# A change to a kernel

A Trainium2 kernel in raw Bass. Each change is traced through the code before it is run; then its result is given, and at the end why.

## The inputs

From the reference program:

~~~python
D_MODEL = 1024
BATCH = 1
SEQ = 1024
DEPTH = 1
HEAD_DIM = 64
SWA_Q_HEADS = 8
SWA_KV_HEADS = 2
SWA_GROUP = SWA_Q_HEADS // SWA_KV_HEADS
WINDOW = 128
FOX_HEADS = 4
MLA_HEADS = 4
MLA_Q_RANK = 256
MLA_KV_RANK = 128
MLA_NOPE_DIM = 64
MLA_ROPE_DIM = 32
MLA_V_DIM = 64
ROPE_THETA = 10000.0
REL_BUCKETS = 32
REL_MAX_DIST = 128
D_FF = 2816
CONV_WIDTH = 3
Q_BLOCK = 128
EPS = 1e-6
NEG_INF = -1e30
SWA_WIDTH = SWA_Q_HEADS * HEAD_DIM
FOX_WIDTH = FOX_HEADS * HEAD_DIM
MLA_WIDTH = MLA_HEADS * MLA_V_DIM
MIX_WIDTH = SWA_WIDTH + FOX_WIDTH + MLA_WIDTH
SWA_COLS = (SWA_Q_HEADS + 2 * SWA_KV_HEADS) * HEAD_DIM
FOX_COLS = 3 * FOX_HEADS * HEAD_DIM + FOX_HEADS
MLA_COLS = MLA_Q_RANK + MLA_KV_RANK + MLA_ROPE_DIM
IN_COLS = SWA_COLS + FOX_COLS + MLA_COLS
MLA_QK_DIM = MLA_NOPE_DIM + MLA_ROPE_DIM
GRID_W = 64
CTX_LEN = 256
N_HEADS = 8
N_KV_HEADS = 2
GQA_GROUP = N_HEADS // N_KV_HEADS
ATT_WIDTH = N_HEADS * HEAD_DIM
KV_WIDTH = N_KV_HEADS * HEAD_DIM
CONV_GROUPS = 8
def setup_inputs(seed=0):
    out = dict(first_inputs(seed))
    for name, value in second_inputs(seed + 1).items():
        if name != "x":
            out[name + "_2"] = value
    return out
def setup_inputs(seed=0):
    import zlib
    import numpy as np
    out = dict(_drawn_inputs(seed))
    spreads = {}
    factors = {'swa_sinks': 7.949,
     'conv_b': 3.275,
     'ctx_2': 6.707,
     'c_ctx_2': 3.308,
     'b_ada_2': 7.706,
     'sink_2': 8.0,
     'g_ffn_2': 5.123}
    for name, (base, spread) in spreads.items():
        noise = np.random.default_rng([zlib.crc32(name.encode()), seed]).standard_normal(out[name].shape)
        drawn = base * np.exp(spread * noise) if base else spread * noise
        out[name] = __import__('jax').numpy.asarray(drawn.astype(out[name].dtype))
    for name, factor in factors.items():
        out[name] = (out[name] * factor).astype(out[name].dtype)
    return out
~~~

## The kernel

This version passes the check below. Parts that the changes do not touch are left out, as marked.

~~~python
import math
from contextlib import ExitStack
import numpy as np
import concourse.bass as bass
from concourse import mybir
F32 = mybir.dt.float32
F32R = mybir.dt.float32r
BF16 = mybir.dt.bfloat16
U32 = mybir.dt.uint32
ALU = mybir.AluOpType
ACT = mybir.ActivationFunctionType
AX_X = mybir.AxisListType.X
P = 128
S = 1024
# ... lines 15 to 27 left out
NE = 16
CAP = 2 * S // NE
# ... lines 30 to 44 left out
for _n, _w in (("ident", P), ("causal", P), ("left", P), ("mean", P), ("swap16", QK), ("swap32", P), ("flip", P), ("slot", 1)):
# ... lines 46 to 48 left out
def bass_two_blocks(nc, T):
    with ExitStack() as ctx:
        def sem(name):
            return ctx.enter_context(nc.semaphore(name))
        def split_views(*parts):
            out, at = [], 0
            with ExitStack() as early:
                for name, kb, shape in parts:
                    if kb * 256 > at:
                        early.enter_context(nc.sbuf_tensor(f"before_{name}", [P, kb * 256 - at], F32))
# ... lines 59 to 72 left out
        arena = [ctx.enter_context(nc.sbuf_tensor(f"arena{i}", [P, n], F32)) for i, n in enumerate((96 * 256, 104 * 256))]
        cols = ctx.enter_context(nc.sbuf_tensor("cols", [P, NCOLS], F32))
        const = ctx.enter_context(nc.sbuf_tensor("const", [P, NCONST], F32))
        tiny = ctx.enter_context(nc.sbuf_tensor("tiny", [P, 480], F32))
        maskbf = ctx.enter_context(nc.sbuf_tensor("maskbf", [P, 3, P], BF16))
        ps = ctx.enter_context(nc.psum_tensor("ps", [P, 8, 512], F32))
        def view(kb, n):
            at = int(kb * 256)
            a = int(kb >= 96)
            return arena[a][:, at - a * 96 * 256:at - a * 96 * 256 + n]
# ... lines 83 to 90 left out
        def banks(b, n):
            return ps[:, b:b + (n + 511) // 512, :].rearrange("p a b -> p (a b)")[:, 0:n]
# ... lines 93 to 95 left out
        KH = view3(96, CH, S)
        xT = view3(96, KT, S)
        wv = view3(64, KT, 384)
        VH = view3(128, NT, 512)
        swaq = view3(144, 4, S)
        swak = view(160, S)
        swav = view3(164, NT, 128)
        swab = view3(168, SWA_H, 256)
        mflip = view3(184, SWA_H, 256)
        sq = [view(176, S), view(180, S)]
        ssq = view(184, S)
        rstdB = view(188, S)
        probs = [view(176, S), view(180, S)]
        probsT = [view(184, S), view(188, S)]
        cq = view3(176, 2, S)
        ckv = view(184, S)
        krope = view(188, S)
        rope1 = view3(192, 2, S)
        qs = [view3(192 + 4 * b, 8, P) for b in range(2)]
        qh = [view(192 + 4 * b, S) for b in range(2)]
        flog = view(8, S)
        ftmp = view(12, S)
        lat_sq = [view(144, S), view(148, S)]
        lat_ssq = view(152, S)
        lat_rstd = view(156, S)
        ropet = view(48, S)
        wuq = view3(3, 2, 4 * QK)
        wukv = view(6, 512)
        gsq = [view(160, 512), view(162, 512)]
        gsq_last = [view(164 + i, 256) for i in range(NT)]
        convm = view3(176, 4, S)
        late_probs = [view(64, S), view(68, S)]
        band = view(152, 320).bitcast(BF16)
        band_last = view(153.25, 256).bitcast(BF16)
        late_probsT = [view(72, S), view(76, S)]
        act = view3(128, FT, HALF)
        yT = view3(64, KT, HALF)
        zT = [view3(160, KT, HALF), yT]
        convy = [[view(80 + 4 * b + 2 * g, HALF) for g in range(2)] for b in range(2)]
        gelu = [view(88 + 2 * b, HALF) for b in range(2)]
        carry = view(92, 2 * FT * 2).rearrange("p (a b) -> p a b", b=2)
        adaA = [view(kb, 2 * D) for kb in (128, 136, 144, 152, 160, 168)]
        adaB = [view(32 + 4 * i, D) for i in range(8)]
        mod_sum = view(80, 3 * D)
        rowA = view(176, 2 * D)[0:2]
        ctxT, hcT = view3(80, KT, CTX), view3(168, KT, CTX)
        ctx_sq, ctx_ssq, ctx_rstd = [view(88, CTX), view(89, CTX)], view(93, CTX), view(94, CTX)
        q2 = view3(128, 4, S)
        k2 = view(144, S)
        v2 = view3(148, NT, 128)
        vT = view(152, S)
        kc = view(164, CTX)
        vc = view3(165, 2, 128)
        rope2 = view3(156, 2, S)
        ropet2 = view(168, S)
        convu = view(192, S)
        convo = view(196, S)
# ... lines 153 to 162 stand in the diff
        xs = [view(96, ROW), view(100.5, ROW)]
        sgate = view(114, S)
        actx = view(118, S)
        yx = [view(148, S), view(152, S)]
        gt2B = view(156, D)
        g_fin = view(160, D)
        silu_b = view3(64, KT, P)
        fin = [view(4 * i, D) for i in range(8)]
        last_rows = xs[0][:, 0:D]
        fsq = view(164, D)
        mod = tiny[:, 128:208].rearrange("p (a b) -> p a b", b=2)
        scT = tiny[:, 208:224].rearrange("p (k b) -> p k b", b=2)
        gsc = tiny[:, 224:248].rearrange("p (a b) -> p a b", b=8)
        sinkB = tiny[:, 248:264].rearrange("p (a b) -> p a b", b=8)
        epst = tiny[:, 264:265]
        nmax = tiny[:, 266:270]
        den = tiny[:, 270:274]
        rec = tiny[:, 278:282]
        vpad = tiny[:, 282:286]
# ... lines 182 to 188 stand in the diff
        idxu = tiny[:, 376:392].bitcast(U32)
        idxs = [tiny[:, 392 + b:393 + b].bitcast(U32) for b in range(2)]
        odxs = [tiny[:, 440 + b:441 + b].bitcast(U32) for b in range(2)]
        gslot = [tiny[:, 396 + b:397 + b] for b in range(2)]
        fss = tiny[:, 400:408]
        apad = tiny[:, 442:454]
        sden = tiny[:, 456:460]
        def sinkcol(layer, u):
            h = u // 2 + 4 * (u % 2)
            return sinkB[:, layer, h:h + 1]
        rms = [tiny[:, 420 + 8 * b:428 + 8 * b] for b in range(2)]
        gpad = tiny[:, 417:418]
        last_ss, last_rs = tiny[:, 416:417], tiny[:, 418:419]
        frs = tiny[:, 408:416]
        relb = view(192, 8)[0:32]
        onehot = view(193, 384)[0:32]
        extm = view(195, 384)[0:8]
        exts = view(197, 384)[0:8]
        ident = con("ident")
        identb, causalb, leftb = maskbf[:, 0, :], maskbf[:, 1, :], maskbf[:, 2, :]
        ext_d = nc.dram_tensor("bias_line", (8, 384), F32, kind="Internal")
        h_d = nc.dram_tensor("routed_rows", (S, ROW), F32, kind="Internal").ap()
        acc_d = nc.dram_tensor("residual_rows", (S, D), F32, kind="Internal").ap()
        par = sem("params_loaded")
        xld = sem("x_loaded")
        wl = [sem(f"slot{s}_loaded") for s in range(12)]
        s_ehi = sem("expert_weight_high_ready")
        s_elo = sem("expert_weight_low_ready")
        s_eu = sem("expert_weight_used")
        s_xhi = sem("columns_high_ready")
        s_thi = sem("gated_columns_high_ready")
        extra = sem("extra_loaded")
        s_bf = sem("masks_cast")
        s_sq = sem("square_done")
        s_add = sem("square_added")
        s_ssq = sem("squares_summed")
        s_stat = sem("sum_broadcast")
        s_md = sem("modulation_chunk_added")
        s_fn = sem("branch_input_normalised")
        s_rtp = sem("row_tile_transposed")
        s_rte = sem("row_tile_evacuated")
        s_rt = sem("root_done")
        s_dg = sem("inverse_root_on_diagonal")
        s_bc = sem("inverse_root_broadcast")
        s_rs = sem("inverse_root_ready")
        s_h = sem("normalised")
        s_hb = sem("shifted")
        s_zn = sem("branch_scaled")
        s_x = sem("residual_added")
        tps = sem("tile_half_computed")
        evv = sem("tile_evacuated_dve")
        eva = sem("tile_evacuated_act")
        vch = sem("dve_chain")
        ach = sem("act_chain")
        gch = sem("pool_chain")
        s_f = sem("forget_abs_ready")
# ... lines 245 to 306 left out
        s_aff = sem("affinity_done")
        s_tkst = [sem("rows_stored0"), sem("rows_stored1")]
        s_at = sem("affinity_transposed")
        s_pos = sem("positions_done")
# ... lines 311 to 339 left out
        NORM_AT = ([(sq, ssq, rstdB)] + [(lat_sq, lat_ssq, lat_rstd)] * 2 + [(sq, ssq, rstdB)] * 2 + [(sq, ssq, rstdB), (sq, ssq, rstdB[:, HALF:S])] * 2
                   + [(ctx_sq, ctx_ssq, ctx_rstd), (sq, ssq, rstdB), (sq, ssq, rstdB)] + [(late_probs, late_probsT[0], late_probsT[1]), (late_probs, late_probsT[0], late_probsT[1][:, HALF:S])])
        class Chain:
            def __init__(self, eng, s):
                self.eng, self.s, self.base, self.k = eng, s, 0, 0
            def mark(self, ins):
                ins.then_inc(self.s, 1)
                self.k += 1
            def need(self):
                self.eng.wait_ge(self.s, self.base + self.k)
            def link(self, ins):
                self.mark(ins)
                self.need()
# ... lines 353 to 378 left out
        def expert_items(e, last):
            turn = [(1, e), (2, e)] if last else [(1, e), (0, e + 1), (2, e)]
            return [(j * KT + k, 4 * n + k // 2, k % 2, ee) for j, (n, ee) in enumerate(turn) for k in range(KT)]
        @block.sync
        def _(sp):
# ... lines 384 to 386 left out
            sp.dma_start(sinkB[:, 0, :], T["swa_sinks"].to_broadcast([P, 8])).then_inc(par, 16)
            sp.dma_start(sinkB[:, 1, :], T["sink_2"].to_broadcast([P, 8])).then_inc(par, 16)
# ... lines 389 to 467 left out
            for g, src in enumerate(IN2):
# ... lines 469 to 497 left out
            sp.dma_start(gt2B, T["b_ada_2"][:, 5 * D:6 * D].to_broadcast([P, D])).then_inc(s_late, 16)
            sp.dma_start(g_fin, T["g_final_2"].rearrange("(a d) -> a d", a=1).to_broadcast([P, D])).then_inc(s_late, 16)
# ... lines 500 to 529 left out
        def _(pe):
            def keep_clock(n):
                for _ in range(n):
# ... lines 533 to 555 left out
            def turn(t, src, n=2):
                for h in range(2):
                    pe.wait_ge(evv if h == 0 else eva, t - n + 1)
                    for j in range(4):
                        i = pe.transpose(ps[:, 2 * (t % n) + h, j * P:(j + 1) * P], src(h, j), ident)
# ... lines 561 to 567 left out
            def units(g, now, before=None, probs=probs, probsT=probsT):
# ... lines 569 to 573 left out
                for u in range(8 if now else 2):
# ... lines 575 to 578 left out
                    if (now or u == 0) and group(w):
                        pe.wait_ge(s_exp, g + (w + 1))
                        after(s_pt, 0, w, 1)
                        for j in range(group(w)[1](w % 8) // P):
                            i = pe.transpose(ps[:, 4 + j // 4, (j % 4) * P:(j % 4 + 1) * P], probs[w % 2][:, j * P:(j + 1) * P], ident)
# ... lines 584 to 600 left out
            def columns(row, n, rows):
                pe.wait_ge(s_row, rows)
                for t in range(n):
                    m = pe.transpose(ps[:, 4, 2 * t:2 * t + 2], row[:, t * P:(t + 1) * P], ident[0:2, 0:2])
# ... lines 605 to 628 left out
            for t in range(13):
                w = P if t < 12 else QK
                pe.wait_ge(s_ilo, 1 + t + 1)
                for h in range(2):
                    tile_free(T_IN + t, h)
                    out, hs = ps[0:w, 2 * ((T_IN + t) % 2) + h, :], slice(h * HALF, (h + 1) * HALF)
                    for k in range(KT):
                        part = slice(k * w, (k + 1) * w)
                        pe.matmul(out, w_hi[:, t % 2, part], n_hi[:, k, hs], start=(k == 0), stop=False)
                        pe.matmul(out, w_hi[:, t % 2, part], n_lo[k][:, hs], start=False, stop=False)
                        m = pe.matmul(out, w_lo[:, t % 2, part], n_hi[:, k, hs], start=False, stop=(k == KT - 1))
# ... lines 640 to 888 left out
            units2(U_END - 8, att(NT - 1, -1, 0, NT - 1, 1), att(NT - 2, -1, 1, NT - 2, 0))
            units2(U_END, None, att(NT - 1, -1, 0, NT - 1, 1))
            pe.wait_ge(s_o, U_END)
            for k in range(4):
                turn(T_AT + k, lambda h, j: att2[:, 4 * h + j, k * P:(k + 1) * P], 4)
            pe.wait_ge(evv, T_OUT2)
            pe.wait_ge(eva, T_OUT2)
            pe.wait_ge(s_clo, 4)
            def output_part2(i, between={}):
                t, h, half = T_OUT2 + i // 2, i % 2, i // KT
                hs = slice(half * HALF, (half + 1) * HALF)
                pe.wait_ge(s_wlo, 2 * G_OUT2 + i + 1)
                tile_free(t, h)
                for k in range(KT):
                    if k in between:
                        between[k]()
                    hi, lo = (o_hi, o_lo) if k < 4 else (c_hi, c_lo)
                    m = passes(ps[:, 2 * (t % 2) + h, :], h, k, hi[:, k % 4, hs], lo[:, k % 4, hs], k == 0, k == KT - 1)
                m.then_inc(tps, 1)
            def row_turn(j):
                h, t = row_tile(j)
                src, bank = (hT if h else xT), (4 if j < 8 else 2 * (j % 2))
                if j < 8 or j >= 10:
                    pe.wait_ge(s_rte, j if j <= 8 else j - 1)
                for k in range(KT):
                    m = pe.transpose(ps[:, bank + k // 4, (k % 4) * P:(k % 4 + 1) * P], src[:, k, t * P:(t + 1) * P], ident)
                m.then_inc(s_rtp, 1)
            def logits(half):
                pe.wait_ge(s_late, 16)
                for k in range(KT):
                    pe.wait_ge(s_hb, (3 + half) * KT + k + 1)
                    m = pe.matmul(ps[0:NE, 7, :], wr[:, k, :], hT[:, k, half * HALF:(half + 1) * HALF], start=(k == 0), stop=(k == KT - 1))
                m.then_inc(s_lgT, 1)
            def logit_rows(half):
                pe.wait_ge(s_lgc, half + 1)
                for i in range(4):
                    t = 4 * half + i
                    m = pe.transpose(ps[:, 6, i * NE:(i + 1) * NE], lgT[:, t * P:(t + 1) * P], ident[0:NE, 0:NE])
                m.then_inc(s_lg, 1)
            for i in range(KT):
                output_part2(i)
            output_part2(KT, {4: lambda: mean(12)})
            output_part2(KT + 1, {2: lambda: spread(12)})
            for i in range(2):
                output_part2(KT + 2 + i, {1: lambda: row_turn(2 * i), 5: lambda: row_turn(2 * i + 1)})
            output_part2(KT + 4, {0: lambda: logits(0), 6: lambda: logit_rows(0)})
            output_part2(KT + 5, {5: lambda: row_turn(4)})
            output_part2(KT + 6, {1: lambda: row_turn(5), 5: lambda: row_turn(6)})
            output_part2(KT + 7, {1: lambda: row_turn(7)})
            mean(13)
            pe.wait_ge(evv, T_OUT2 + 8)
            pe.wait_ge(eva, T_OUT2 + 8)
            row_turn(8)
            row_turn(9)
            spread(13)
            logits(1)
            row_turn(10)
# ... lines 946 to 951 stand in the diff
            m.then_inc(s_at, 1)
            for j in range(12, 2 * NT):
                row_turn(j)
            pe.wait_ge(s_sb, 1)
            pe.wait_ge(s_rte, 2 * NT)
            for k in range(KT):
                if k % 2 == 0:
                    loaded("gate2", k // 2, 0)
                for c in range(2):
                    m = pe.matmul(ps[:, 2 + c, :], silu_b[:, k, :], slot[k // 2][:, (k % 2) * D + c * 512:(k % 2) * D + (c + 1) * 512],
                                  start=(k == 0), stop=(k == KT - 1))
            m.then_inc(s_g2, 1)
            pe.wait_ge(s_pos, 1)
            for e in range(NE):
                if e >= 2:
                    pe.wait_ge(s_cnt, e - 1)
                for c in range(2):
                    b = 4 + 2 * (e % 2) + c
                    m = pe.matmul(ps[:, b, :], identb[0:NE, e:e + 1].to_broadcast([NE, P]), posbf[:, c * 512:(c + 1) * 512], start=True, stop=True)
                m.then_inc(s_pb, 1)
            pe.wait_ge(s_cnt, NE)
            pe.wait_ge(s_g2e, 1)
            def item(n, k, hi, lo, bank):
                r = k % RING
                pe.wait_ge(s_elo, n + 1)
                for c in range(2):
                    w, out = slice(c * 512, (c + 1) * 512), ps[:, bank + c, :]
                    pe.matmul(out, hi[:, k, :], e_hi[:, r, w], start=(k == 0), stop=False)
                    pe.matmul(out, lo[:, k, :], e_hi[:, r, w], start=False, stop=False)
                    m = pe.matmul(out, hi[:, k, :], e_lo[:, r, w], start=False, stop=(k == KT - 1))
                m.then_inc(s_eu, 1)
            def turn_rows(e, b):
                pe.wait_ge(s_gat[b], 8 * e + (16 - 8 * b))
                for k in range(KT):
                    m = pe.transpose(ps[:, 4 + k // 4, (k % 4) * P:(k % 4 + 1) * P], xs[b][:, k * P:(k + 1) * P], ident)
                m.then_inc(s_xt, 1)
            def gate(n, b, ks):
                for k in ks:
                    item(n + k, k, x_hi[:, b], x_lo[:, b], 0)
            def expert(e, b, last=False):
                if not last:
                    turn_rows(e + 1, 1 - b)
                for k in range(KT):
                    item(expert_item(e, k), k, x_hi[:, b], x_lo[:, b], 2)
                if not last:
                    pe.wait_ge(s_xe, e + 2)
                    pe.wait_ge(s_sg, e + 1)
                    gate(expert_item(e, KT), 1 - b, range(4))
                pe.wait_ge(s_ga, e + 1)
                for k in range(KT):
                    m = pe.transpose(ps[:, 4 + k // 4, (k % 4) * P:(k % 4 + 1) * P], actx[:, k * P:(k + 1) * P], ident)
                m.then_inc(s_at2, 1)
                if not last:
                    gate(expert_item(e, KT), 1 - b, range(4, KT))
                pe.wait_ge(s_ae, e + 1)
                pe.wait_ge(s_ys, e + 1)
# ... lines 1008 to 1018 left out
        def _(act_e):
            ac = Chain(act_e, ach)
            sqn = [0, 0]
            def squares(i, src, ready, between={}):
                sqs, sm, _ = NORM_AT[i]
# ... lines 1024 to 1037 left out
            def spread(i):
                act_e.wait_ge(s_bc, i + 1)
                act_e.activation(NORM_AT[i][2][:, 0:NORM_N[i]], banks(NORM_PS[i], NORM_N[i]), ACT.Copy).then_inc(s_rs, 1)
# ... lines 1041 to 1063 left out
            act_e.activation(rowA, banks(0, 2 * D)[0:2], ACT.Copy).then_inc(s_row, 1)
# ... lines 1065 to 1104 left out
            ac.link(act_e.activation(ftmp[0:4], ftmp[0:4], ACT.Exp, scale=-1.0))
# ... lines 1106 to 1115 left out
            def exps(n, g, cols_of, src, probs=probs, layer=None):
                for u in range(n):
# ... lines 1118 to 1123 left out
                    if layer is not None:
                        act_e.activation(probs[u % 2][:, 0:w], probs[u % 2][:, 0:w], ACT.Exp, bias=nmax[:, c:c + 1], scale=-1.0, accum_out=den[:, c:c + 1]).then_inc(s_exp, 1)
# ... lines 1126 to 1128 left out
                    act_e.activation(probs[u % 2][:, 0:w], src(u), ACT.Exp, bias=nmax[:, c:c + 1], accum_out=den[:, c:c + 1]).then_inc(s_exp, 1)
# ... lines 1130 to 1136 left out
            for j in range(2):
                c, w = groups[j]
                with act_e.Fori(0, CH // 2) as m:
                    exps(8, m * 8 + (U_DENSE + 32 * j), lambda u: (u + 1) * P, lambda u: banks(2 * (u % 2), (u + 1) * P))
                    act_e.wait_ge(s_o, U_DENSE + 32 * j)
                    for i in range(2):
                        act_e.activation(gsq[i][:, 0:w], mixed[:, bass.ds(2 * m + i, 1), c:c + w].rearrange("p a c -> p (a c)"), ACT.Square,
                                         accum_out=gss[:, bass.ds(2 * m + i, 1), j:j + 1].rearrange("p a c -> p (a c)"))
            c, w = groups[2]
            for i in range(NT):
                act_e.wait_ge(s_o, U_ATT2 - NT + i + 1)
                ac.mark(act_e.activation(gsq_last[i], mixed[:, i, c:c + w], ACT.Square, accum_out=gss[:, i, 2:3]))
# ... lines 1149 to 1158 left out
            ac.need()
            for j, (c, w) in enumerate(groups):
# ... lines 1161 to 1164 left out
            for k in range(KT):
                g = T_MT + k
                act_e.wait_ge(tps, 2 * g + 2)
                act_e.activation(m_hi[:, :, k * HALF:(k + 1) * HALF], banks(2 * (g % 4), S).rearrange("p (a b) -> p a b", a=2), ACT.Copy, scale=col("group", k)).then_inc(eva, 1)
# ... lines 1169 to 1308 left out
            for k in range(4):
                g = T_AT + k
                act_e.wait_ge(tps, 2 * g + 2)
                act_e.activation(o_hi[:, k, :], banks(2 * (g % 4), S), ACT.Copy).then_inc(eva, 1)
# ... lines 1313 to 1321 left out
            def router_exp(half):
                act_e.wait_ge(s_rm, half + 1)
                act_e.activation(aff[:, 4 * half:4 * half + 4, :], aff[:, 4 * half:4 * half + 4, :], ACT.Exp).then_inc(s_re, 1)
            def row_out(j):
# ... lines 1326 to 1329 left out
                if h:
                    act_e.wait_ge(s_aff, j // 8 + 1)
                    act_e.activation(tok[j % 2][:, D:ROW], aff[:, t, :], ACT.Copy)
                act_e.activation(tok[j % 2][:, 0:D], banks(4 if j < 8 else 2 * (j % 2), D), ACT.Copy).then_inc(s_rte, 1)
# ... lines 1334 to 1355 left out
            def columns(e, b):
                act_e.wait_ge(s_xt, e + 1)
                act_e.activation(x_hi[:, b].rearrange("p a b -> p (a b)"), banks(4, D), ACT.Copy).then_inc(s_xhi, 1)
            def silu(e, used):
# ... lines 1360 to 1362 left out
                act_e.activation(sgate, banks(0, D), ACT.Silu).then_inc(s_sg, 1)
# ... lines 1364 to 1368 left out
            def expert(e, b, last=False):
                for i, sl, a, ee in expert_items(e, last):
# ... lines 1371 to 1376 left out
                    if i == (KT + 4 if last else 2 * KT):
                        act_e.wait_ge(s_at2, e + 1)
                        act_e.activation(t_hi.rearrange("p a b -> p (a b)"), banks(4, D), ACT.Copy).then_inc(s_thi, 1)
# ... lines 1380 to 1390 left out
            for i in range(NT):
                act_e.wait_ge(s_fl[i], 16)
                ac.mark(act_e.activation(fsq, fin[i], ACT.Square, accum_out=fss[:, i:i + 1]))
                ac.need()
                act_e.activation(frs[:, i:i + 1], fss[:, i:i + 1], ACT.Sqrt, bias=epst, scale=1.0 / D).then_inc(s_frt, 1)
            act_e.wait_ge(s_lr, 1)
            ac.link(act_e.activation(fsq, last_rows, ACT.Square, accum_out=last_ss))
            act_e.activation(last_rs, last_ss, ACT.Sqrt, bias=epst, scale=1.0 / D).then_inc(s_frt, 1)
        @block.vector
        def _(v):
            vc_ = Chain(v, vch)
            done = [0, 0]
            def sums(i, between={}):
                sqs, sm, rs = NORM_AT[i]
                n = NORM_N[i]
                for k in range(1, NORM_K[i]):
# ... lines 1407 to 1411 left out
                    v.tensor_tensor(sm[:, 0:n], sm[:, 0:n], sqs[k % 2][:, 0:n], ALU.add).then_inc(s_add, 1)
# ... lines 1413 to 1418 left out
            def diagonal(i):
                v.wait_ge(s_rt, i + 1)
                nt = NORM_N[i] // P
                vc_.link(v.reciprocal(rms[i % 2][:, 0:nt], rms[i % 2][:, 0:nt]))
                v.scalar_tensor_tensor(NORM_AT[i][0][0][:, 0:nt * P].rearrange("p (t c) -> p t c", t=nt), rms[i % 2][:, 0:nt].unsqueeze(2).to_broadcast([P, nt, P]), float(D),
                                       ident.unsqueeze(1).to_broadcast([P, nt, P]), ALU.mult, ALU.mult).then_inc(s_dg, 1)
# ... lines 1425 to 1430 left out
            vc_.mark(v.memset(epst, EPS))
            v.wait_ge(par, 16 * NPAR)
            vc_.mark(v.tensor_copy(identb, ident))
            vc_.mark(v.tensor_copy(causalb, con("causal")))
            vc_.mark(v.tensor_copy(leftb, con("left")))
            vc_.mark(v.tensor_scalar(sinkB, sinkB, -1.0, None, ALU.mult))
            vc_.need()
            v.tensor_copy(vpad[:, 3:4], epst).then_inc(s_bf, 1)
            v.wait_ge(s_bl, 1)
            v.tensor_tensor(exts, ps[0:8, 4, 0:384], extm, ALU.add).then_inc(s_bls, 1)
# ... lines 1441 to 1454 left out
            v.tensor_copy(swab.rearrange("p a b -> p (a b)"), banks(4, 2048))
# ... lines 1456 to 1460 left out
            vc_.mark(v.tensor_copy(mod[:, 0:2 * KT, :], ps[:, 4, 0:4 * KT].rearrange("p (a b) -> p a b", b=2)))
            for t in range(13):
# ... lines 1463 to 1477 left out
                else:
                    half0(g, krope[64:96, lo], src[64:96])
                    v.tensor_scalar(flog[0:4, lo], src[0:4], fbias[0:4], None, ALU.add).then_inc(evv, 1)
# ... lines 1481 to 1497 left out
            vc_.link(v.tensor_scalar(flog[0:4], flog[0:4], 0.0, None, ALU.min))
            vc_.link(v.tensor_tensor(ftmp[0:4], flog[0:4], ftmp[0:4], ALU.subtract))
            vc_.link(v.tensor_tensor_scan(flog[0:4], ftmp[0:4], ftmp[0:4], 0.0, ALU.add, ALU.min))
            v.tensor_scalar(flog[0:4], flog[0:4], -1.0, None, ALU.mult).then_inc(s_fd, 1)
            def rotate(i, x, c, s, tmp, r):
                v.wait_ge(s_sw, i + 1)
                vc_.mark(v.tensor_tensor(tmp[r], banks(4, S)[r], s[r], ALU.mult))
                vc_.link(v.tensor_tensor(x[r], x[r], c[r], ALU.mult))
                v.tensor_tensor(x[r], x[r], tmp[r], ALU.add).then_inc(s_rot, 1)
# ... lines 1507 to 1522 left out
            def units(g, now, before=None, probs=probs, probsT=probsT):
# ... lines 1524 to 1528 left out
                for u in range(8 if now else 2):
                    if now:
                        c = u % 4
                        v.wait_ge(s_S, g + (u + 1))
                        if now[3] is None:
                            v.tensor_reduce(nmax[:, c:c + 1], now[0](u), AX_X, ALU.max, negate=True).then_inc(s_max, 1)
                        else:
                            after(s_T, -1, u, 2)
                            v.tensor_tensor_reduce(probs[u % 2][:, 0:now[1](u)], now[0](u), now[4](u), -1.0, sinkcol(now[3], u),
                                                   ALU.add, ALU.min, nmax[:, c:c + 1]).then_inc(s_max, 1)
                    w = u - 1
                    if (now or u == 0) and group(w):
# ... lines 1541 to 1543 left out
                        v.tensor_copy(probsT[w % 2][:, 0:n], banks(4, n)).then_inc(s_pt, 1)
                    w = u - 2
                    if group(w):
                        c = w % 4
                        v.wait_ge(s_pv, g + (w + 1))
                        if group(w)[3] is not None:
                            v.wait_ge(s_sx, g + (w + 1 - (U_ATT2 - U_DENSE) * group(w)[3]))
                            vc_.link(v.tensor_tensor(den[:, c:c + 1], den[:, c:c + 1], sden[:, c:c + 1], ALU.add))
                        vc_.link(v.reciprocal(rec[:, c:c + 1], den[:, c:c + 1]))
# ... lines 1553 to 1558 left out
            def dense(h):
                return lambda u: banks(2 * (u % 2), (u + 1) * P), lambda u: (u + 1) * P, lambda u: mixed[:, u, bass.ds(h * HD + 512, HD)], None
# ... lines 1561 to 1577 left out
            for k in range(KT):
                g = T_MT + k
                v.wait_ge(eva, g + 1)
                v.scalar_tensor_tensor(m_lo[:, :, k * HALF:(k + 1) * HALF], banks(2 * (g % 4), S).rearrange("p (a b) -> p a b", a=2), col("group", k),
# ... lines 1582 to 1585 left out
            def branch_added(base, y, gain, rs, ks, hs):
                for k in ks:
                    v.scalar_tensor_tensor(y[:, k, :], y[:, k, :], col(gain, k), rs, ALU.mult, ALU.mult).then_inc(s_zn, 1)
                    v.wait_ge(s_zn, base + k + 1)
                    v.tensor_tensor(xT[:, k, hs], xT[:, k, hs], y[:, k, :], ALU.add).then_inc(s_x, 1)
# ... lines 1591 to 1609 left out
            def split_input(half):
# ... lines 1611 to 1614 left out
                for k in range(KT):
                    tmp = sq[k % 2][:, 0:HALF]
                    vc_.link(v.scalar_tensor_tensor(tmp, xT[:, k, hs], col("ffn_pre", k), rstdB[:, hs], ALU.mult, ALU.mult))
# ... lines 1618 to 1620 left out
            def modulated(half, rs, hi, lo):
                for i in range(KT + 1):
# ... lines 1623 to 1626 left out
                    if i:
                        k = i - 1
                        v.wait_ge(s_hb, 2 * KT * half + i)
                        v.scalar_tensor_tensor(lo[:, k, :], sq[k % 2][:, 0:HALF], mod[:, k, 0:1], hi[:, k, :].bitcast(F32), ALU.add, ALU.subtract).then_inc(s_hhi, 1)
# ... lines 1631 to 1633 left out
            for half in range(2):
                p0 = half * FT
                def taps(j, bs=(0, 1)):
                    for b in bs:
# ... lines 1638 to 1640 left out
                        for q in range(2):
                            t = 2 * j + (q * FT + b)
                            vc_.mark(v.scalar_tensor_tensor(convy[b][q][:, 1:HALF], ps[:, 2 * b + q, 0:HALF - 1], cols[:, bass.ds(t + w1, 1)],
                                                            convy[b][q][:, 1:HALF], ALU.mult, ALU.add))
                            if half:
                                vc_.mark(v.scalar_tensor_tensor(convy[b][q][:, 0:1], carry[:, bass.ds(t, 1), 1:2].rearrange("p a b -> p (a b)"), cols[:, bass.ds(t + w1, 1)],
                                                                convy[b][q][:, 0:1], ALU.mult, ALU.add))
                        vc_.need()
                        for q in range(2):
                            t = 2 * j + (q * FT + b)
                            two = carry[:, bass.ds(t, 1), :].rearrange("p a b -> p (a b)")
                            if half:
                                vc_.mark(v.scalar_tensor_tensor(convy[b][q][:, 0:2], two, cols[:, bass.ds(t + w0, 1)],
                                                                convy[b][q][:, 0:2], ALU.mult, ALU.add))
                            else:
                                vc_.mark(v.tensor_copy(two, ps[:, 2 * b + q, HALF - 2:HALF]))
                            last = v.scalar_tensor_tensor(convy[b][q][:, 2:HALF], ps[:, 2 * b + q, 0:HALF - 2], cols[:, bass.ds(t + w0, 1)],
                                                          convy[b][q][:, 2:HALF], ALU.mult, ALU.add)
                            if half:
                                vc_.mark(last) if q == 0 else last.then_inc(s_uv, 1)
                            elif q == 1:
                                last.then_inc(s_uv, 1)
                        if half:
                            vc_.mark(v.memset(vpad[:, 3:4], 0.0))
# ... lines 1665 to 1668 left out
                if half:
                    v.wait_ge(s_mod, 2)
                    vc_.link(v.tensor_scalar(mod[:, 2 * KT:5 * KT, 0], ps[:, 4, 0:3 * KT], float(D), None, ALU.mult))
                    vc_.mark(v.tensor_tensor(mod[:, :, 0], mod[:, :, 0], col("b_ada", 0, 40), ALU.add))
                    vc_.mark(v.tensor_tensor(mod[:, 0:2 * KT, 1], mod[:, 0:2 * KT, 1], col("b_ada", 0, 2 * KT), ALU.add))
                    vc_.need()
                    for i, (row, b, g) in enumerate(((8, 0, "g_mix"), (8, 1, "g_mix"), (32, 0, "g_ffn"))):
                        vc_.mark(v.scalar_tensor_tensor(gsc[:, i, :], mod[:, row:row + 8, b], 1.0, col(g, 0, 8), ALU.add, ALU.mult))
                    vc_.need()
# ... lines 1678 to 1694 left out
                if half == 0:
                    v.wait_ge(s_act, FT + 1)
                    for i in range(3 * KT):
# ... lines 1698 to 1701 left out
                        else:
                            v.wait_ge(s_md, i - 2)
                            v.scalar_tensor_tensor(total, w, weight, total, ALU.mult, ALU.add).then_inc(s_md, 1)
# ... lines 1705 to 1742 left out
                part0(T_IB + i, k2[:, hi] if i == 0 else q2[:, 2 * i - 2, hi], HD ** -0.5 if i else 1.0)
            half0(T_V2, v2[:, 0:NT // 2, :].rearrange("p a c -> p (a c)"), ps[:, b0(T_V2), :]).then_inc(evv, 1)
            v.wait_ge(s_cx, 2)
            for t in range(12):
                g = T_CV + t
                if t < 5:
                    rotate(5 + t, q2[:, t - 1, :] if t else k2, rope2[:, 0, :], rope2[:, 1, :], ropet2, slice(0, P))
                c, part = t // 3, t % 3
                both = banks(b0(g), S)
                v.wait_ge(tps, 2 * g + 2)
                if part == 0:
                    if c:
                        v.wait_ge(s_cv, c)
                    v.tensor_copy(convu, both).then_inc(evv, 1)
                    v.wait_ge(evv, g + 1)
                elif part == 1:
                    vc_.need()
                    vc_.link(v.tensor_tensor(convu, both, convu, ALU.mult))
                    v.tensor_copy(vpad[:, 0:1], epst).then_inc(evv, 1)
                    vc_.link(v.tensor_scalar(convo, convu, col("conv2", 4 + c), None, ALU.mult))
                    vc_.link(v.scalar_tensor_tensor(convo[:, 1:S], convu[:, 0:S - 1], col("conv2", c), convo[:, 1:S], ALU.mult, ALU.add))
                    vc_.link(v.scalar_tensor_tensor(convo[:, 0:S - 1], convu[:, 1:S], col("conv2", 8 + c), convo[:, 0:S - 1], ALU.mult, ALU.add))
                else:
                    vc_.link(v.tensor_tensor(convm[:, c, :], both, convo, ALU.mult))
                    v.tensor_copy(vpad[:, 0:1], epst).then_inc(evv, 1)
                    v.tensor_copy(vpad[:, 1:2], epst).then_inc(s_cv, 1)
            def att(n, nl):
                at = 512 - nl
                mask = band if nl == 3 * P else band[:, P:] if isinstance(n, int) and n == 0 else band_last
                return (lambda u: banks(2 * (u % 2), 1024)[:, at:512 + CTX], lambda u: nl + CTX, lambda u: att2[:, n, hd(u):hd(u) + HD], 1, lambda u: mask)
            def units2(g, now, before=None):
                units(g, now, before, late_probs, late_probsT)
            units2(U_ATT2, att(0, 2 * P))
            units2(U_ATT2 + 8, att(1, 3 * P), att(0, 2 * P))
            for n in range(2, NT - 1):
                units2(n * 8 + U_ATT2, att(n, 3 * P), att(n - 1, 3 * P if n > 1 else 2 * P))
            units2(U_END - 8, att(NT - 1, 2 * P), att(NT - 2, 3 * P))
            units2(U_END, None, att(NT - 1, 2 * P))
            for k in range(4):
                g = T_AT + k
                v.wait_ge(eva, g + 1)
                v.tensor_tensor(o_lo[:, k, :], banks(2 * (g % 4), S), o_hi[:, k, :].bitcast(F32), ALU.subtract).then_inc(evv, 1)
            def gated(i):
                hs, m = slice(i // KT * HALF, (i // KT + 1) * HALF), i % KT
                v.wait_ge(tps, 2 * T_OUT2 + i + 1)
                v.scalar_tensor_tensor(xT[:, m, hs], ps[:, b0(T_OUT2 + i // 2) + i % 2, :], mod[:, m + 16, 0:1], xT[:, m, hs],
                                       ALU.mult, ALU.add).then_inc(eva if i % 2 else evv, 1)
            def scaled(half, rs, ks):
                hs = slice(half * HALF, (half + 1) * HALF)
                for k in ks:
                    v.scalar_tensor_tensor(hT[:, k, hs], xT[:, k, hs], gsc[:, 2, k:k + 1], rs, ALU.mult, ALU.mult).then_inc(s_h, 1)
            def affinity(half):
                part = slice(4 * half, 4 * half + 4)
                lg = ps[:, 6, 0:4 * NE].rearrange("p (a b) -> p a b", a=4)
                v.wait_ge(s_lg, half + 1)
                vc_.link(v.tensor_reduce(rmx[:, part], lg, AX_X, ALU.max))
                v.tensor_tensor(aff[:, part, :], lg, rmx[:, part].unsqueeze(2).to_broadcast([P, 4, NE]), ALU.subtract).then_inc(s_rm, 1)
# ... lines 1800 to 1807 stand in the diff
            rs = spread_ready(12)
            scaled(0, rs, range(4))
            gated(KT + 1)
            scaled(0, rs, range(4, KT))
            def second_gated(k):
                gated(KT + k)
                if k == 3:
# ... lines 1815 to 1832 stand in the diff
                    v.wait_ge(s_late, 48)
                    v.tensor_tensor(gt2B, banks(2, D), gt2B, ALU.add).then_inc(s_g2e, 1)
                if e:
                    v.wait_ge(s_cnt, e)
                v.wait_ge(s_pb, e + 1)
                v.tensor_scalar(cntj, banks(4 + 2 * (e % 2), S), con("slot"), None, ALU.is_le, ALU.add, accum_out=idxf[:, e:e + 1]).then_inc(s_cnt, 1)
                v.wait_ge(s_cnt, e + 1)
                v.tensor_copy(idxu[:, e:e + 1], idxf[:, e:e + 1]).then_inc(s_idx, 1)
            v.memset(vpad[:, 0:1], 0.0).then_inc(s_ys, 1)
            def columns_low(e, b):
                v.wait_ge(s_xhi, e + 1)
                v.tensor_tensor(x_lo[:, b].rearrange("p a b -> p (a b)"), banks(4, D), x_hi[:, b].rearrange("p a b -> p (a b)").bitcast(F32), ALU.subtract).then_inc(s_xe, 1)
            def part_low(n, sl, a):
                r = (2 * sl + a) % RING
                v.wait_ge(s_ehi, n + 1)
                v.tensor_tensor(e_lo[:, r, :], slot[sl][:, a * D:(a + 1) * D], e_hi[:, r, :].bitcast(F32), ALU.subtract).then_inc(s_elo, 1)
            def output(e, b, used):
                v.wait_ge(s_eu, used)
                v.wait_ge(s_gs, e + 1)
                v.wait_ge(s_yf, e + 1)
                v.scalar_tensor_tensor(yx[b], banks(6, D), gslot[b], gt2B, ALU.mult, ALU.mult).then_inc(s_ys, 1)
            def expert(e, b, last=False):
                v.wait_ge(s_gat[b], 8 * e + (16 - 8 * b))
                v.tensor_copy(gslot[b], xs[b][:, bass.ds(e + D, 1)]).then_inc(s_gs, 1)
                for i, sl, a, _ in expert_items(e, last):
                    if i == RING - 1 and not (isinstance(e, int) and e == 0):
                        output(e - 1, 1 - b, expert_item(e, 0))
                    if not last and i == 4:
                        columns_low(e + 1, 1 - b)
                    if i == KT + RING - 1:
                        v.wait_ge(s_sg, e + 1)
                        v.wait_ge(s_eu, expert_item(e, KT))
                        v.tensor_tensor(actx, banks(2, D), sgate, ALU.mult).then_inc(s_ga, 1)
                    if i == (KT + 4 if last else 2 * KT):
                        v.wait_ge(s_thi, e + 1)
                        v.tensor_tensor(t_lo.rearrange("p a b -> p (a b)"), banks(4, D), t_hi.rearrange("p a b -> p (a b)").bitcast(F32), ALU.subtract).then_inc(s_ae, 1)
                    part_low(expert_item(e, i), sl, a)
            columns_low(0, 0)
            for k in range(KT):
                part_low(k, k // 2, k % 2)
            expert(0, 0)
            with v.Fori(0, NE // 2 - 1) as q:
                for b in range(2):
                    expert(2 * q + (1 + b), 1 - b)
            expert(NE - 1, 1, last=True)
            for i in range(NT):
                v.wait_ge(s_frt, i + 1)
                vc_.link(v.reciprocal(frs[:, i:i + 1], frs[:, i:i + 1]))
                v.scalar_tensor_tensor(fin[i], fin[i], frs[:, i:i + 1], g_fin, ALU.mult, ALU.mult).then_inc(s_fo, 1)
            output(NE - 1, 1, expert_item(NE - 1, 2 * KT))
            v.wait_ge(s_ys, NE + 1)
            v.wait_ge(s_gat[0], 16 * (NE // 2 + 1))
            v.tensor_tensor(last_rows, last_rows, yx[1], ALU.add).then_inc(s_lr, 1)
            v.wait_ge(s_frt, NT + 1)
            vc_.link(v.reciprocal(last_rs, last_rs))
            v.scalar_tensor_tensor(last_rows, last_rows, last_rs, g_fin, ALU.mult, ALU.mult).then_inc(s_fo, 1)
        @block.gpsimd
        def _(gp):
# ... lines 1891 to 1916 left out
            def zero_queries():
                for b in range(2):
                    gc.mark(gp.memset(qs[b][HD:P, 0:4, :], 0.0))
                    gc.mark(gp.memset(qs[b][0:HD, 4:8, :], 0.0))
            def stage(src, q0, b):
# ... lines 1922 to 1924 left out
            gc.need()
            stage(swaq, slice(0, P), 0)
            stage(swaq, slice(P, 2 * P), 1)
            with gp.Fori(1, NT // 2) as m:
                for b in range(2):
                    n = 2 * m + b
                    gp.wait_ge(s_S, m * 16 + 8 * (b - 1))
                    stage(swaq, bass.ds(n * P, P), b)
# ... lines 1933 to 1977 left out
            gc.link(gp.tensor_copy(band[:, 2 * P:3 * P], causalb))
# ... lines 1979 to 1981 left out
            gc.need()
            stage(q2, slice(0, P), 0)
            stage(q2, slice(P, 2 * P), 1)
# ... lines 1985 to 1994 left out
            with gp.Fori(1, NT // 2 - 1) as m:
                for b in range(2):
                    n = 2 * m + b
                    gp.wait_ge(s_S, m * 16 + (U_ATT2 + 8 * (b - 1)))
                    stage(q2, bass.ds(n * P, P), b)
            gp.wait_ge(s_S, U_ATT2 + 8 * (NT - 3))
            stage(q2, slice(S - 2 * P, S - P), 0)
            gp.wait_ge(s_S, U_ATT2 + 8 * (NT - 2))
            stage(q2, slice(S - P, S), 1)
# ... lines 2004 to 2008 left out
            def gather(e):
                b = e % 2
                gp.wait_ge(s_idx, e + 1)
                gc.link(gp.tensor_copy(idxs[b], idxu[:, e:e + 1]))
# ... lines 2013 to 2017 left out
            for e in range(NE):
# ... lines 2019 to 2023 left out
                gc.link(gp.tensor_copy(odxs[b], idxu[:, e:e + 1]))
# ... lines 2025 to 2035 left out
                gp.indirect_dma_start(out=acc_d, out_offset=bass.IndirectOffsetOnAxis(ap=odxs[b], axis=0), in_=yx[b], in_offset=None,
                                      compute_op=ALU.add).then_inc(s_sc[b], 16)
# ... lines 2038 to 2044 left out
def _constants():
# ... lines 2046 to 2049 left out
    put("ident", np.eye(P))
# ... lines 2051 to 2063 left out
    pos = np.arange(S, dtype=np.float32)
    inv = (np.float32(10000.0) ** (-(np.arange(16, dtype=np.float32) * np.float32(2.0) / np.float32(32)))).astype(np.float32)
    ang = pos[None, :] * inv[:, None]
# ... lines 2067 to 2120 left out
~~~

## The check

Each version is built for the chip and then run in the instruction-level simulator with its race detector on. The run must end, and the outputs must be finite and agree with the reference within bounds. A version can fail by a data race, a semaphore race, a deadlock, NaN or inf, wrong values, a read of memory that it has not written, or a refusal by the build. The simulator fills memory that was never written with NaN and refuses most reads of bytes that still belong to an earlier tile. The race detector takes semaphore waits and drains, with what follows from them, as order. Queue order serves between TensorE's matmuls and transposes, except in the row-tile case below; on another engine it does not order a compute instruction's write after an earlier compute instruction's read, whatever the distance. It also counts as data races, when nothing orders them, two engines on one PSUM bank and 32-partition quadrant, reads included; two matmuls from different row tiles of one tiling mode into one bank and quadrant; and two Pool instructions in which different Q7 cores both read or both write the same 16 partitions, the cores being counted from each operand's start partition. A wait on an engine's compute instruction covers its earlier compute instructions. Most reads of SBUF or PSUM bytes last written under another tensor's name are refused, padding included.

## Change 1, to the kernel above

~~~diff
--- before.py
+++ after.py
@@ -153,10 +153,11 @@
         att2 = view3(32, NT, 512)
         tok = [view(34, ROW), view(38.5, ROW)]
         aff = tiny[:, 0:128].rearrange("p (a b) -> p a b", a=NT)
-        work = view(132, S)[0:NE]
+        aff32 = view(33, 2 * P)
+        chunk, ranked, turned, merged = view(128, 2 * P), view(129, P), view(129.5, P), [view(130, P), view(130.5, P)]
+        picks, counted, equals = view(176, S), view(180, S), view(184, S)
         lgT = view(43, S)[0:NE]
         hT = view3(144, KT, S)
-        pos = view(136, S)[0:NE]
         posbf = view(140, 512)[0:NE].bitcast(BF16)
         wr = view(32, KT * NE).rearrange("p (k e) -> p k e", k=KT)
         cntj = view(192, S)
@@ -182,7 +183,7 @@
         gss = tiny[:, 286:310].rearrange("p (a b) -> p a b", b=3)
         grs = tiny[:, 310:334].rearrange("p (a b) -> p a b", b=3)
         fbias = tiny[:, 334:335]
-        top8 = tiny[:, 336:344]
+        thr, above, room = tiny[:, 336:337], tiny[:, 337:338], tiny[:, 338:339]
         rsum = tiny[:, 344:352]
         rmx = tiny[:, 352:360]
         idxf = tiny[:, 360:376]
@@ -946,6 +947,9 @@
             logit_rows(1)
             row_turn(11)
             pe.wait_ge(s_aff, 2)
+            for r in range(2):
+                m = pe.transpose(ps[:, 7, r * P:(r + 1) * P], aff32[:, r * P:(r + 1) * P], ident)
+            m.then_inc(s_at, 1)
             pe.wait_ge(s_rte, 8)
             for i in range(NT):
                 m = pe.transpose(ps[0:NE, 4 + i // 4, (i % 4) * P:(i % 4 + 1) * P], aff[:, i, :], ident)
@@ -1800,8 +1804,11 @@
                 v.wait_ge(s_re, half + 1)
                 vc_.link(v.tensor_reduce(rsum[:, part], aff[:, part, :], AX_X, ALU.add))
                 vc_.link(v.reciprocal(rsum[:, part], rsum[:, part]))
-                v.tensor_tensor(aff[:, part, :], aff[:, part, :], rsum[:, part].unsqueeze(2).to_broadcast([P, 4, NE]), ALU.mult).then_inc(s_aff, 1)
+                vc_.link(v.tensor_tensor(aff[:, part, :], aff[:, part, :], rsum[:, part].unsqueeze(2).to_broadcast([P, 4, NE]), ALU.mult))
+                spaced = aff32.rearrange("p (r c e) -> p c r e", r=2, c=4)[:, 2 * half:2 * half + 2, :, 0:NE]
+                v.tensor_copy(spaced, aff[:, part, :].rearrange("p (c r) e -> p c r e", r=2)).then_inc(s_aff, 1)
             gated(0)
+            vc_.mark(v.memset(aff32, 0.0))
             sums(12, {k: (lambda k=k: gated(k)) for k in range(1, KT)})
             diagonal(12)
             gated(KT)
@@ -1815,18 +1822,38 @@
                     affinity(0)
             sums(13, {k: (lambda k=k: second_gated(k)) for k in range(2, KT)})
             scaled(1, inverse(13), range(KT))
+            vc_.mark(v.memset(picks[0:48], 0.0))
             affinity(1)
             for k in range(KT):
                 last = v.tensor_scalar(silu_b[:, k, :], con("mean"), scT[:, k, 0:1], float(D), ALU.mult, ALU.mult)
             last.then_inc(s_sb, 1)
             v.wait_ge(s_at, 1)
-            vc_.link(v.tensor_copy(work, ps[0:NE, 4:6, :].rearrange("p a b -> p (a b)")))
-            for _ in range(CAP // 8):
-                vc_.link(v.max(top8[0:NE], work))
-                vc_.link(v.match_replace(work, top8[0:NE], work, -1.0))
-            vc_.link(v.tensor_scalar(work, work, 0.0, None, ALU.is_lt))
-            vc_.link(v.tensor_tensor_scan(pos, work, work, 0.0, ALU.add, ALU.max))
-            v.tensor_copy(posbf, pos).then_inc(s_pos, 1)
+            vc_.link(v.tensor_copy(chunk, ps[:, 7, 0:2 * P]))
+            for r in range(CAP // 8):
+                eight = ranked[:, 8 * r:8 * r + 8]
+                vc_.link(v.max(eight, chunk))
+                if r < CAP // 8 - 1:
+                    vc_.link(v.match_replace(chunk, eight, chunk, -1.0))
+            def merge(lists, out, n):
+                upper = lists[n:2 * n, ::-1]
+                vc_.link(v.tensor_tensor(turned[0:n], upper, upper, ALU.max))
+                vc_.link(v.tensor_tensor(out[0:n], lists[0:n], turned[0:n], ALU.max))
+            merge(ranked, merged[0], 64)
+            for stage in range(7):
+                x, y = [merged[(stage + j) % 2][0:64].rearrange("p (g s d) -> p g s d", s=2, d=64 >> stage) for j in range(2)]
+                for j, op in enumerate((ALU.max, ALU.min)):
+                    vc_.mark(v.tensor_tensor(y[:, :, j, :], x[:, :, 0, :], x[:, :, 1, :], op))
+                vc_.need()
+            merge(merged[1], merged[0], 32)
+            vc_.link(v.tensor_reduce(thr[0:32], merged[0][0:32], AX_X, ALU.min))
+            v.wait_ge(s_at, 2)
+            wide = banks(4, S)[0:NE]
+            vc_.mark(v.tensor_scalar(picks[0:NE], wide, thr[0:NE], None, ALU.is_gt, ALU.add, accum_out=above[0:NE]))
+            vc_.link(v.tensor_scalar(picks[32:32 + NE], wide, thr[0:NE], None, ALU.is_equal))
+            vc_.mark(v.tensor_scalar(room[0:NE], above[0:NE], -1.0, float(CAP), ALU.mult, ALU.add))
+            vc_.link(v.tensor_tensor_scan(counted[0:48], picks[0:48], picks[0:48], 0.0, ALU.add, ALU.max))
+            vc_.link(v.tensor_copy(equals[0:NE], counted[32:32 + NE]))
+            v.scalar_tensor_tensor(posbf, equals[0:NE], room[0:NE], counted[0:NE], ALU.min, ALU.add).then_inc(s_pos, 1)
             for e in range(NE):
                 if e == 2:
                     v.wait_ge(s_g2, 1)
~~~

### Trace

1. The hunks, in order.
- Views: `work` and `pos` go. New are `aff32` at 33 KiB (256 fp32, arena0), `chunk` 128, `ranked` 129, `turned` 129.5, `merged` 130 and 130.5, `picks` 176, `counted` 180, `equals` 184 (arena1).
- `top8` is replaced by `thr`, `above`, `room` in `tiny[:, 336:339]`.
- PE: two transposes of `aff32` into bank 7, columns 0:256, with a new increment of `s_at`. The old transposes now bring `s_at` to 2.
- DVE `affinity`: the multiply is linked, and a copy into `aff32` carries `s_aff`. A memset of `aff32` follows `gated(0)`.
- DVE: a memset of `picks[0:48]`, chunked top-128, merges, threshold, scan, `posbf`.

2. `aff32` space. `wr` spans 32 to 32.5 KiB and `tok[0]` starts at 34, so 33 to 34 is free of both. `att2` spans 32 to 48 KiB. Its last readers are the PE `turn(T_AT + k, ...)` transposes. `gated(0)` waits `tps >= 2*T_OUT2 + 1`, a later PE instruction, so the memset follows those reads. All views carry the arena's name. The memset is marked, and the `vc_.link` calls in `affinity(0)` wait on the full count before the copy into `spaced`.

3. Layout. A column of `aff32` is r*128 + c*32 + e. `aff` tile t = 4*half + 2c' + r goes to c = 2*half + c'. After transpose r, partition 32c + e holds expert e for tile 2c + r. `chunk` therefore holds 256 tokens per partition, experts on rows 0-15 of each quadrant, and zeros on rows 16-31. Both sides of the copy have shape [P, 2, 2, 16]. All 1024 tokens appear once.

4. Does bank 7 get overwritten under a reader? `logits(1)` writes `ps[0:NE, 7, :]`. `logit_rows(1)` waits `s_lgc >= 2`, which by its name marks the evacuation into `lgT`; the incrementing line is left out. The new transposes come later on PE and also wait `s_aff >= 2`. Row turns for j >= 8 use bank `2 * (j % 2)`, so banks 0-3. Row turns for j < 8 use banks 4-5. ACT's `row_out` reads the same banks. The DVE read of bank 7 waits `s_at >= 1`, on the last new transpose. The next PE write to bank 7 is e = 1, c = 1 (b = 4 + 2 + 1), behind `pe.wait_ge(s_pos, 1)`. No second engine meets bank 7 in that window.

5. `s_at` counts. Both increments come from PE matmul-class instructions, which the Trainium skill, PSUM — Partial Sum Buffer, says complete in program order. DVE waits 1 and then 2. The printed lines show no other waiter. Value 1 can only mean the bank 7 transposes.

6. Is `picks` (176 to 180 KiB) free at its memset? This is the old `sq[0]`, and the start of `convm` (176 to 192). Norms 12 and 13 use `late_probs` and `late_probsT` at 64 to 80, by the tail of `NORM_AT`. `hT` spans 144 to 176 exactly. `convm` is split into `c_hi`/`c_lo`, and PE waits `s_clo >= 4` before `output_part2`. The addresses of `c_hi`, `c_lo`, `o_hi`, `o_lo` are left out. The memset follows `sums(13)`, which runs `gated(KT + 7)` with `tps >= 2*T_OUT2 + 16`, the last output matmul. PE reads of any split at 176 are thus covered. `counted` and `equals` are written later still.

7. `chunk` to `merged` span 128 to 131 KiB, formerly `q2`, which was last staged by Pool during attention and is covered by the later scores and outputs. `xT` ends at 128. The addresses of the expert-phase splits are left out; DVE's `part_low` and `columns_low` come after the `s_cnt` waits. The removed `work` and `pos` took 132 to 140, so 128 to 131 is newly touched, but no printed line writes it concurrently.

8. Ranking loop. CAP = 128 gives 16 trips. Trip 0 writes `ranked[:, 0:8]` and replaces those values with -1. Trip 15 writes `120:128` without a replace. Every step is linked. The zero rows yield zeros, all finite. The list is descending if `max` emits its eight in descending order; the Trainium skill does not say.

9. First merge, n = 64. `upper = ranked[64:128, ::-1]` is both inputs, with the same start partition, and the output is `turned[0:64]`. The start-partition check in the Trainium skill, VectorE: DVE Perf Modes, compares SBUF inputs only, and these agree; the second op reads partitions 0:64 twice. Step -1 is an element step on the free dim. The max of a descending and an ascending list is the top 128 of the union, shaped falling then rising. Quadrants 0 and 2 pair, as do 1 and 3.

10. Bitonic stages. Stage 0 has d = 64, g = 1, reads `merged[0]`, writes `merged[1]`. Stage 3 has d = 8, g = 8, reads 1, writes 0. Stage 6 has d = 1, g = 64, reads 0, writes 1. Max goes to the first half, so the result is descending in `merged[1]`. The two ops write disjoint halves, and `need()` orders each overwrite after the previous reads. `merge(merged[1], merged[0], 32)` moves 32:64 to 0:32; `turned` is rewritten after linked reads. The min over 128 values is the 128th largest, in `thr[0:32]`.

11. Threshold ops. `wide` is banks 4-5, rows 0:16, after `s_at >= 2`. Is `picks[0:NE]` written after the memset? The links in `affinity(1)` cover it. `is_gt` gives `above`, and the link on `is_equal` covers both ops before `room = 128 - above`. The `is_equal` op reads a PSUM tensor and an SBUF pointer scalar on partition 0 and writes partitions 32:48, a quadrant start; it has one SBUF input. Both transposes pass fp32 uncast, so equality holds exactly. ACT's reads of banks 4-5 ended by `s_rte >= 8`, and PE rewrites them after `s_pos`.

12. Scan and positions. The scan covers rows 0:48, with rows 16:32 zeroed by the memset, so nothing unwritten is read. max(state + x, x) is a running count. Its link also covers `room`. `equals` moves rows 32:48 to 0:16, so the last op has all inputs at partition 0. `posbf` = min(equals, room) + count above. It rises by one at each chosen token, never by two, because a token is either above or equal, and it ends at 128. Integers up to 128 are exact in bf16. Ties go to the earliest tokens. `posbf` is fully written over [16, 1024].

13. Weighing. No printed line gives a race, an unwritten read or a wrong count. The residual risks, in order of being met, are a build objection to the reversed slice or the partition-shifted outputs, an unseen user of 128 to 131 KiB, and the order of `max` output. The riskiest new access is the PE write to bank 7 over the logits, closed by `pe.wait_ge(s_lgc, half + 1)` and `pe.wait_ge(s_aff, 2)`. The forecast is a pass.

Verdict before the run: it passes the check (chance of passing: 77 in 100).

### Result

The version passed the check. It also gave the right result on a Trainium2 chip.

## Why change 1 passed

A near version read memory that it had not written, or went out of bounds:

~~~text
RuntimeError: Attempt to read data for sbuf tensor arena1 (id: 48) accessed memory that's potentially conflicting with
  - c_lo (line 59, 
~~~

From that version to this one:

~~~diff
--- before.py
+++ after.py
@@ -1823,4 +1823,5 @@
             sums(13, {k: (lambda k=k: second_gated(k)) for k in range(2, KT)})
             scaled(1, inverse(13), range(KT))
+            vc_.mark(v.memset(picks[0:48], 0.0))
             affinity(1)
             for k in range(KT):
~~~

The weakest place is the scan `v.tensor_tensor_scan(counted[0:48], picks[0:48], picks[0:48], ...)`. It reads 48 partitions of `picks`, but the threshold ops write only `picks[0:NE]` and `picks[32:32 + NE]`, rows 0 to 15 and 32 to 47. Rows 16 to 31 get no value from them.

`vc_.mark(v.memset(picks[0:48], 0.0))` writes all 48 rows under the name `arena1`, and the links in `affinity(1)` order it before the threshold ops and the scan.

The rule comes from the description of the check: most reads of bytes last written under another tensor's name are refused. The near version lacks only this memset. Its message names a read of `arena1` in conflict with `c_lo`, so those bytes were last written as `c_lo`. The message does not name the instruction; the scan is the only printed instruction that reads `picks`, and the rows 16 to 31 that it takes are the part that only the memset covers.

The passing kernel had no such read: `work` and `pos` were limited to `[0:NE]` and written in full first.

Only rows 0 to 15 and 32 to 47 of `counted` are used later. The Trainium skill, VectorE: DVE Perf Modes, describes partition lanes as independent, so stale rows would likely not reach `posbf` on a chip; not run.

The trace in hindsight. Step 12 decided it: it saw that the scan covers rows 0:48 and that the memset supplies rows 16:32. Step 13 ranked the bank 7 write as riskiest, whereas the fault that a run shows lies at `picks`. Steps 4, 6 and 7 rested on left-out lines; the near version's message indicates that `c_lo` overlaps `picks`, as step 6 allowed. The result settles that the build accepts `[::-1]` and the partition-shifted outputs, and shows no conflict at 128 to 131 KiB. The right result on the chip supports step 8's assumption about the order of `max`.

To carry over. When one instruction reads a partition range that spans several separately written blocks of a reused buffer, list the rows each writer covers and check that the gaps are written first under the name the read uses.
